# A change to a kernel

A Trainium2 kernel in Tile. Each change is traced through the code before it is run; then its result is given, and at the end why.

## The inputs

From the reference program:

~~~python
D_MODEL = 2048
BATCH = 1
SEQ = 512
DEPTH = 1
CHUNK = 64
PLE_DIM = 256
EPS = 1e-6
A_HEADS = 8
A_HEAD_DIM = 128
A_WIDTH = A_HEADS * A_HEAD_DIM
IDX_HEADS = 16
IDX_DIM = 64
TOPK_MAX = 256
R_HEADS = 8
R_KEY_DIM = 128
R_VAL_DIM = 128
R_WIDTH = R_HEADS * R_VAL_DIM
ROPE_BASE = 10000.0
N_BUCKETS = 32
MAX_DISTANCE = 128
SPLITS = (A_WIDTH, A_WIDTH, A_WIDTH, A_WIDTH,
          IDX_HEADS * IDX_DIM, IDX_DIM, IDX_HEADS,
          R_HEADS * R_KEY_DIM, R_HEADS * R_KEY_DIM,
          R_WIDTH, R_WIDTH,
          D_MODEL, D_MODEL)
IN_WIDTH = int(sum(SPLITS))
SPLIT_POINTS = tuple(int(s) for s in np.cumsum(SPLITS)[:-1])
kernel_name = 'hybrid_dsa_retention_gated_block'
_drawn_inputs = setup_inputs
def setup_inputs(seed: int = 0) -> dict:
    key = jax.random.key(seed)
    ks = jax.random.split(key, 14)
    f32 = jnp.float32
    x = jax.random.normal(ks[0], (BATCH, SEQ, D_MODEL), f32)
    p = jax.random.normal(ks[1], (DEPTH, BATCH, SEQ, PLE_DIM), f32)
    offsets = jax.random.randint(ks[2], (BATCH, 1), 0, 64) * CHUNK
    positions = (offsets + jnp.arange(SEQ)[None, :]).astype(jnp.int32)
    w_in = jax.random.normal(ks[3], (DEPTH, D_MODEL, IN_WIDTH), f32) * D_MODEL ** -0.5
    norm_gain = 1.0 + 0.02 * jax.random.normal(ks[4], (DEPTH, D_MODEL), f32)
    w_a_out = jax.random.normal(ks[5], (DEPTH, A_WIDTH, D_MODEL), f32) * A_WIDTH ** -0.5
    w_b_out = jax.random.normal(ks[6], (DEPTH, R_WIDTH, D_MODEL), f32) * R_WIDTH ** -0.5
    w_o = jax.random.normal(ks[7], (DEPTH, D_MODEL, D_MODEL), f32) * D_MODEL ** -0.5
    ret_gn_gain = 1.0 + 0.02 * jax.random.normal(ks[8], (DEPTH, R_WIDTH), f32)
    w_ple = jax.random.normal(ks[9], (DEPTH, PLE_DIM, D_MODEL), f32) * PLE_DIM ** -0.5
    w_ple_gate = jax.random.normal(ks[10], (DEPTH, D_MODEL, D_MODEL), f32) * D_MODEL ** -0.5
    rel_bias = 0.5 * jax.random.normal(ks[11], (N_BUCKETS, A_HEADS), f32)
    final_gain = 1.0 + 0.02 * jax.random.normal(ks[12], (D_MODEL,), f32)
    return {'x': x, 'p': p, 'positions': positions, 'w_in': w_in, 'norm_gain': norm_gain,
            'w_a_out': w_a_out, 'w_b_out': w_b_out, 'w_o': w_o, 'ret_gn_gain': ret_gn_gain,
            'w_ple': w_ple, 'w_ple_gate': w_ple_gate, 'rel_bias': rel_bias,
            'final_gain': final_gain}
def setup_inputs(seed=0):
    import zlib
    import numpy as np
    out = dict(_drawn_inputs(seed))
    spreads = {}
    factors = {'norm_gain': 4.383, 'ret_gn_gain': 8.0, 'rel_bias': 3.247, 'final_gain': 2.908}
    for name, (base, spread) in spreads.items():
        noise = np.random.default_rng([zlib.crc32(name.encode()), seed]).standard_normal(out[name].shape)
        drawn = base * np.exp(spread * noise) if base else spread * noise
        out[name] = __import__('jax').numpy.asarray(drawn.astype(out[name].dtype))
    for name, factor in factors.items():
        out[name] = (out[name] * factor).astype(out[name].dtype)
    return out
~~~

## The kernel

This version passes the check below. Parts that the changes do not touch are left out, as marked.

~~~python
import collections
import contextlib
import heapq
import math
import concourse.bass as bass
import concourse.tile as tile
from concourse import mybir
F32 = mybir.dt.float32
F32R = mybir.dt.float32r
BF = mybir.dt.bfloat16
I32 = mybir.dt.int32
AF = mybir.ActivationFunctionType
OP = mybir.AluOpType
L = 512
# ... lines 15 to 19 left out
NEG = -1e30
TOFF = [0, 128, 384, 768]
# ... lines 22 to 29 left out
def block_kernel(tc, xT, pT, posb, posq, w_in, w_v, w_ik, w_a, w_b, w_o, w_ple, w_gate,
                 w_gt, w_pt, fgb, tab, gains, cst, dec, out, out_a, out_b):
    nc = tc.nc
    pe, dve, act, pool, sp = nc.tensor, nc.vector, nc.scalar, nc.gpsimd, nc.sync
    with contextlib.ExitStack() as ctx:
        cp = ctx.enter_context(tc.tile_pool(name="consts", bufs=1))
        up = ctx.enter_context(tc.tile_pool(name="slots", bufs=U_BUFS))
        bp = ctx.enter_context(tc.tile_pool(name="big", bufs=BIG_BUFS))
        wp = ctx.enter_context(tc.tile_pool(name="weights", bufs=W_BUFS))
        sm = ctx.enter_context(tc.tile_pool(name="small", bufs=8))
        pp = ctx.enter_context(tc.tile_pool(name="psum", bufs=8, space=bass.MemoryType.PSUM))
        dp = ctx.enter_context(tc.tile_pool(name="dram", bufs=1, space=bass.MemoryType.DRAM))
        if MANUAL:
            ctx.enter_context(tc.manual_schedule())
        def U(name, dt=F32):
            return up.tile([128, L], dt, name=name, tag="u")
        def B(name, dt=F32):
            return bp.tile([128, 1280], dt, name=name, tag="b")
        def P(name):
            return pp.tile([128, L], F32, name=name, tag="p")
# ... lines 50 to 58 left out
        state = {"raw": 0, "split": 0, "rate": BG_RATE}
        in_raws = set()
        def raw(src, k0, nk, cols, plus=None):
            raws.append((src, k0, nk, cols, plus))
            return len(raws) - 1
        def block(src, chunks, cols=128):
            ids, k0 = [], 0
            for nk in chunks:
                ids.append(len(units))
                units.append((raw(src, k0, nk, cols), None, nk, cols))
                k0 += nk
            return ids
        def block_pair(s1, s2):
            b11, b12, b21, b22 = (s1, 0), (s2, 0), (s1, 8), (s2, 8)
            first = len(units)
            t = raw(*b12, 8, 128, b22)
            w11, w21, w22 = (raw(*b, 8, 128) for b in (b11, b21, b22))
            for r, plus in ((t, b11), (w11, b12), (w21, None), (w22, None), (t, w21), (t, None), (w11, None)):
                units.append((r, plus, 8, 128))
            return list(range(first, first + 7))
        def view(t, nk, cols):
            return t.rearrange("p a c -> p (a c)")[:, 0:nk * cols].rearrange("p (a c) -> p a c", c=cols)
        def add_block(r, b):
            src, k0 = b
            pool.dma_start(out=raw_tiles[r], in_=src[:, k0:k0 + 8, :], accum_op=OP.add)
        def load_to(n):
            need = max((u[0] for u in units[:n]), default=-1) + 1
            while state["raw"] < need:
                i = state["raw"]
                src, k0, nk, cols, plus = raws[i]
                if nk * cols <= L and i < 4:
                    t = U("wraw4").rearrange("p (a c) -> p a c", c=128)
                else:
                    t = wp.tile([128, 8, 128], F32, name="wraw", tag="wraw", bufs=RAW_BUFS)
                sp.dma_start(view(t, nk, cols), src[:, k0:k0 + nk, :])
                raw_tiles[i] = t
                if plus is not None:
                    add_block(i, plus)
                state["raw"] += 1
        def split_to(n):
            while state["split"] < min(n, len(units)):
                i = state["split"]
# ... lines 101 to 105 left out
                if i in in_raws:
                    t = wp.tile([128, 2, 512], F32R, name="whl", tag="wraw", bufs=RAW_BUFS)
                    h, l = t[:, 0:1], t[:, 1:2]
                elif nk * cols == L:
                    h, l = (U(n, F32R).rearrange("p (a c) -> p a c", c=cols) for n in ("wh4", "wl4"))
                else:
                    h, l = (view(wp.tile([128, 8, 128], F32R, name=n, tag=n), nk, cols) for n in ("wh", "wl"))
                act.activation(h, raw, AF.Copy)
                def rest(r=r, plus=plus, l=l, raw=raw, h=h):
                    if unfinished.pop(r, None) is None:
# ... lines 116 to 119 left out
                    elif plus is not None:
                        add_block(r, plus)
                unfinished[r] = rest
                later(1, rest)
                loaded[i] = (h, l)
                state["split"] += 1
        todo = collections.deque()
# ... lines 127 to 129 left out
        def later(n, f):
            if n <= 0:
                return f()
            tick[1] += 1
            heapq.heappush(soon, (tick[0] + n, tick[1], f))
        def step():
# ... lines 136 to 138 left out
            f = todo.popleft() if todo else None
            if f is not None:
# ... lines 141 to 143 left out
        def drain():
            while todo or soon:
                step()
        def ksteps(ids):
            return [(i, k) for i in ids for k in range(units[i][2])]
        def gemms(jobs, ahead=None, order=None, each=None):
            pss = [P(j[4]) for j in jobs]
            seqs = [ksteps(j[0]) for j in jobs]
            late = order is not None
            order = order or range(len(seqs[0]))
            for s in order:
                for ps, seq, (_, w, parts, c, _) in zip(pss, seqs, jobs):
                    i, k = seq[s]
                    if k == 0:
                        split_to(i + (ahead or AHEAD) - (late and s > 0))
# ... lines 159 to 162 left out
                    pe.matmul(o, h[:, k, w], a, start=(s == order[0]), stop=False)
                    pe.matmul(o, h[:, k, w], b, start=False, stop=False)
                    pe.matmul(o, l[:, k, w], a, start=False, stop=(s == order[-1]))
                    step()
                if each is not None:
                    each(s)
            return pss
        ALL = slice(0, L)
        def gemm(ids, parts, name, c=ALL, order=None):
# ... lines 172 to 182 stand in the diff
                f(t, x, y)
                done(t[:, LO], t[:, HI], i, c)
            def last():
                copy("e3", p)
                out(dve.tensor_sub, p, E["pv"], 1, HI)
                out(dve.tensor_add, r, E["e3"], 1, LO)
            after = {
                0: lambda: copy("pv", v),
                1: lambda: copy("e1", p),
                2: lambda: out(dve.tensor_sub, q, E["e1"], 0, LO),
                4: lambda: copy("e2", p),
                5: lambda: out(dve.tensor_sub, v, E["e2"], 0, HI),
                6: last,
            }
            banks = (v, p, q, r, p, v, p)
            runs = [(n, range(8), True) for n in range(7)]
            if late:
                runs[0:2] = [(n, range(7), False) for n in (0, 1)] + [(n, (7,), True) for n in (0, 1)]
            count = 0
            for n, ks, end in runs:
                i, o = ids[n], banks[n]
                if ks[0] == 0:
                    split_to(i + AHEAD - (late and n == 1))
                    load_to(i + AHEAD + LOADS)
                parts = (1, 0) if n in (4, 6) else (0, 1)
                for part in parts:
                    w, c = loaded[i][part], (ALL, LO)[part]
                    for k in ks:
                        pe.matmul(o[:, c], w[:, k], X[PRODUCTS[n]][k][:, c], start=(n < 4 and part == 0 and k == 0),
                                  stop=(part == parts[1] and k == 7), skip_group_check=True)
                        count += 1
                        if count % 2 == 0:
# ... lines 215 to 220 stand in the diff
            def parts(n, k, src, sign=1.0):
                t = U(name + n, F32R)
                act.activation(t[:, LO], src, AF.Copy, scale=sign)
                if sign > 0:
# ... lines 225 to 234 stand in the diff
                dve.tensor_sub(t2[:, LO], x[:, LO], x[:, HI])
                dve.tensor_sub(t1[:, LO], x[:, HI], y[:, HI])
                dve.tensor_sub(t1[:, HI], x[:, LO], t1[:, LO])
                dve.tensor_sub(t2[:, HI], y[:, LO], t1[:, HI])
            def one(k, i):
                if i == 0:
                    parts("a11", k, lo(k)[:, LO], -1.0)
                    parts("a12", k, hi(k)[:, LO])
                elif i == 1:
                    sums(k)
                    parts("s3", k, T[k][1][:, LO])
                elif i == 2:
                    parts("s1", k, T[k][0][:, LO])
                    parts("s2", k, T[k][0][:, HI])
                else:
                    parts("s4", k, T.pop(k)[1][:, HI])
                    parts("a22", k, hi(k)[:, HI])
            return X, one
        X_STEPS = 4
        K8 = (8, 8)
        col = lambda g, m: w_in[g + m]
        AQ, AK, AZ, IQ, RQ, RK, RZ, GA, GB = 0, 8, 16, 24, 32, 40, 48, 56, 72
        u_ik = block(w_ik, (2, 2, 4, 4, 4), 208)
        u_iq = [None] + [block(col(IQ, m), K8) for m in range(1, 8)]
        u_rv, u_av = ([block(w_v[i], (2,) * 8, 512) for i in g] for g in ((0, 1), (2, 3)))
        u_r, u_g = [], []
        for h in range(NH):
            u_r.append(block_pair(col(RQ, h), col(RK, h)))
            for n in (2 * h, 2 * h + 1):
                g, m = ((GB, 2 * n), (GA, 2 * n - 16))[n >= 8]
                u_g.append(block_pair(col(g, m), col(g, m + 1)))
        u_rz = [block_pair(col(RZ, m), col(RZ, m + 1)) for m in range(0, NH, 2)]
        u_qk = [block_pair(col(AQ, h), col(AK, h)) for h in range(NH)]
        u_az = [block_pair(col(AZ, h), col(AZ, h + 1)) for h in range(0, NH, 2)]
        u_wb = [block(w_b[m], (8,)) for m in range(16)]
        PAIRED = [m + 8 * i for m in range(8) for i in range(2)]
# ... lines 271 to 277 stand in the diff
        sp.dma_start(g_sb, gains)
        ng, fg, gn = g_sb[:, 0:16], g_sb[:, 16:32], g_sb[:, 32:40]
        xs = []
        for k in range(KT):
            if k in (1, 2, 4, 8, 12):
                load_to(state["raw"] + 1)
            if k < 10:
                t = U("xk")
                sp.dma_start(t, xT[:, k, :])
                xs.append(t)
            elif k % 2 == 0:
                t = B("xk2")
                sp.dma_start(t[:, 0:1024].rearrange("p (a c) -> p a c", a=2), xT[:, k:k + 2, :])
                xs += [t[:, 0:512], t[:, 512:1024]]
        cs = cp.tile([128, 130], F32, name="cs")
        ident, invf, halfpi = cs[:, 0:128], cs[:, 128:129], cs[:, 129:130]
# ... lines 294 to 312 stand in the diff
        wact = cp.tile([128, 16], F32, name="wact")
        act.activation(wact, mhalf, AF.Copy)
        ps_w = P("ps_warm")
        for i in range(WARM):
            pe.matmul(ps_w, warm[:, 0:128], warm, start=(i == 0), stop=(i == WARM - 1))
        def x_split(k):
            h = U("hh", F32R)
            l = U("hl", F32R)
            act.activation(h, xs[k], AF.Copy, scale=ng[:, k:k + 1])
            dve.scalar_tensor_tensor(l, xs[k], ng[:, k:k + 1], h.bitcast(F32), op0=OP.mult, op1=OP.subtract)
            hparts.append((h, l))
        def rstd_nat(name, ts=range(NT)):
            ps = P("ps_ms")
            for t in ts:
                pe.matmul(ps[:, t:t + 1], acc[0][:, tok(t)], ones[:, 0:1], start=True, stop=True)
            r = cp.tile([128, NT], F32, name=name)
# ... lines 329 to 332 left out
        def bcast(r, name, ts=range(NT)):
# ... lines 334 to 338 left out
            act.activation(o[:, c], ps[:, c], AF.Copy)
# ... lines 340 to 346 left out
        sp.dma_start(cs, cst)
        sp.dma_start(pos_i, posb)
        sp.dma_start(posq_i, posq)
        sp.dma_start(tb, tab)
        for k in range(2, KT):
            todo.append(lambda k=k: x_split(k))
            if k in (4, 5):
                todo.append(None)
            if k == 11:
                todo.extend([None] * 5)
        for k in range(KT):
            todo.extend([lambda k=k: rms_acc(xs[k], k), None])
        ps_ikw, ps_iq0 = gemms([(u_ik, slice(0, 80), hparts, ALL, "ps_ikw"),
                                (u_ik, slice(80, 208), hparts, slice(128, L), "ps_iq")], 2)
        def iq_split(ps):
            ta = U("ta", F32R)
            tz = U("tz", F32R)
            act.activation(ta[0:64, 128:], ps[0:64, 128:], AF.Copy)
            act.activation(tz[64:128, 128:], ps[64:128, 128:], AF.Copy)
# ... lines 366 to 368 left out
        R = {}
        kraw = U("kraw")
        act.activation(kraw[:80, :], ps_ikw[:80, :], AF.Copy)
        ix = iq_split(ps_iq0)
        def f_sum():
            dve.tensor_add(acc[0], acc[0], acc[1])
        def f_rnat():
            R["nat"] = rstd_nat("r_nat")
            acc[0] = acc[1] = None
            r2w = cp.tile([128, NT], F32, name="r2w")
            dve.tensor_mul(r2w, R["nat"], R["nat"])
            dve.tensor_scalar(r2w, r2w, 2.0 ** -5, None, op0=OP.mult)
            R["r2w"] = r2w
        wq = cp.tile([128, NT, 16], F32, name="wq")
        def f_keys1():
# ... lines 384 to 389 left out
            for t in range(NT):
                c = slice(128 * t, 128 * t + 64)
                dve.tensor_scalar(kn[:, c], ps[:, c], R["nat"][:, t:t + 1], None, op0=OP.mult)
                dve.tensor_scalar(wq[:, t, :], ps[:, 128 * t + 64:128 * t + 80], R["r2w"][:, t:t + 1], None,
# ... lines 394 to 399 left out
            R["k"] = kn, kmv, krs
        def f_keys2():
            kn, kmv, krs = R["k"]
# ... lines 403 to 408 left out
            R["kd"] = kd
        def f_keys3():
            ps = P("ps_kT")
            for t in range(NT):
                pe.transpose(ps[:, tok(t)], R["kd"][:, tok(t)], ident)
            ikh = U("ikh", F32R)
            ikl = U("ikl", F32R)
            act.activation(ikh, ps, AF.Copy)
            dve.tensor_sub(ikl, ps, ikh.bitcast(F32))
            R["ik"] = ikh, ikl
        relf = U("relf")
        thr = cp.tile([128, 128], F32, name="thr")
        d3 = cp.tile([128, 3, 32], BF, name="d3")
        def f_bcast():
            R["b"] = bcast(R["nat"], "r_b")[0]
        def f_pos():
            rel_i = U("rel_i", I32)
            pool.tensor_tensor(rel_i, pos_i, pos_i[:, 0:1].to_broadcast([128, L]), op=OP.subtract)
# ... lines 427 to 430 left out
            dl = cp.tile([128, 32], F32, name="dl")
# ... lines 432 to 436 left out
        def f_rope1():
# ... lines 438 to 443 left out
            R["ang"], R["kk"] = ang, kk
        def f_turns(i):
            ang = R["ang"]
            for c in (PI_A, PI_B, PI_C, PI_D)[2 * i:2 * i + 2]:
                dve.scalar_tensor_tensor(ang, R["kk"], -c, ang, op0=OP.mult, op1=OP.add)
            if i:
                dve.tensor_scalar(ang, ang, PI_CLAMP, -PI_CLAMP, op0=OP.min, op1=OP.max)
        def f_rope2():
            ang = R["ang"]
# ... lines 453 to 456 left out
            act.activation(ct, ang, AF.Sin, scale=-1.0, bias=halfpi)
            dve.tensor_scalar(st[0:64, :], st[0:64, :], -1.0, None, op0=OP.mult)
            R["ct"], R["st"] = ct, st
        N3 = [None] * 3
        todo.extend(N3 * 3 + [f_sum] + N3 * 3 + [f_rnat] + N3 * 3 + [f_bcast, None, f_keys1] + N3 * 3 + [f_keys2] + N3 * 2 + [f_keys3] + N3 * 2)
        later(80, f_pos)
        later(96, f_rope1)
        later(104, lambda: f_turns(0))
        later(112, lambda: f_turns(1))
        later(120, f_rope2)
        def index_score(n, lhsT, t):
            ikh, ikl = R["ik"]
# ... lines 469 to 473 left out
            rl = U("relu")
            act.activation(rl[:, :ln], ps[:, :ln], AF.Relu)
            if n == 0 and t == 1:
                R["isc"] = B("isc")
            a = R["isc"][:, IOFF[t]:IOFF[t] + ln]
            if n == 0:
                dve.tensor_scalar(a, rl[:, :ln], wq[:, t, n:n + 1], None, op0=OP.mult)
            else:
                dve.scalar_tensor_tensor(a, rl[:, :ln], wq[:, t, n:n + 1], a, op0=OP.mult, op1=OP.add)
        def index_tile(m, ix):
            todo.extend(N3)
            for s in range(2):
                for t in range(1, NT):
                    todo.append(lambda s=s, t=t: index_score(2 * m + s, ix[s], t))
        index_tile(0, ix)
# ... lines 489 to 496 stand in the diff
            dve.memset(mneg[:, 0:128], 0.0)
            dve.memset(mneg[0:64, 64:128], NEG)
        todo.append(f_masks)
        state["rate"] = BG_RATES[0]
        def topk_round(t, last):
            a = R["isc"][:, IOFF[t]:IOFF[t] + 128 * (t + 1)]
            m8 = S("m8", 8)
# ... lines 504 to 516 stand in the diff
            t, gs = b
            ln = 128 * (t + 1)
            if i == 0:
                bias_e[b] = bp.tile([128, 2560], BF, name="mk", tag="b")
            q = 4 * gs[i // 4] + i % 4
            dve.tensor_scalar(bias_e[b][:, ln * i:ln * i + ln], relf[:, :ln], thr[:, q:q + 1], None, op0=OP.is_ge)
        def bias_mm(b):
            t, gs = b
# ... lines 525 to 534 left out
        def bias_out(b, ps):
# ... lines 536 to 538 left out
            act.activation(e[:, :ln * len(gs)], ps[:, :ln * len(gs)], AF.Copy)
            for n, g in enumerate(gs):
                dst = bass.AP(tensor=scr.tensor, offset=scr.offset + 16 * (g % 8) * 1280 + TOFF[t],
                              ap=[[1280, 16], [128 * 1280, NH], [1, ln]])
                later(4 * n, lambda dst=dst, n=n: act.dma_start(dst, e[:, ln * n:ln * n + ln]))
# ... lines 544 to 546 left out
        hd = dp.tile([56, 128, L], F32, name="hd")
        x_at = {(n, k): hd[8 * i + k] for i, n in enumerate(PRODUCTS) for k in range(8)}
        xn = {}
        def xn_load(k):
            for i in (k, k + 8):
                xn[i] = U("xn")
                sp.dma_start(xn[i], xT[:, i, :])
        def xn_norm(k):
            for i in (k, k + 8):
                dve.scalar_tensor_tensor(xn[i], xn[i], ng[:, i:i + 1], R["b"], op0=OP.mult, op1=OP.mult)
        _, h_step = combos(lambda k: xn[k], lambda k: xn[k + 8], "h", lambda n, k: x_at[n, k])
        bg.append(lambda: xn_load(0))
        for k in range(8):
            if k < 7:
                bg.append(lambda k=k: xn_load(k + 1))
            bg.append(lambda k=k: xn_norm(k))
            bg.extend([lambda k=k, i=i: h_step(k, i) for i in range(X_STEPS)])
        for r in range(16):
            for t in range(1, NT):
                bg.append(lambda r=r, t=t: topk_round(t, r == 15))
        bg.append(mask_store)
        banks = [(t, tuple(range(8 * t + g, 8 * t + g + n))) for t, n in enumerate((4, 2, 1, 1)) for g in range(0, 8, n)]
        for n in range(0, len(banks), 2):
            two = banks[n:n + 2]
            bg.extend([lambda b=b, i=i: bias_mask(b, i) for b in two for i in range(4 * len(b[1]))])
            bg.append(lambda two=two: later(6, lambda: bias_banks(two)))
        def split(src, name, lag=0):
            h = U(name + "h", F32R)
            l = U(name + "l", F32R)
            later(lag, lambda: act.activation(h, src, AF.Copy))
            later(lag and lag + 1, lambda: dve.tensor_sub(l, src, h.bitcast(F32)))
            return h, l
# ... lines 579 to 582 left out
        def values(ids, name, each=lambda s: None):
            pss = [P("ps_vn") for _ in range(NT)]
            seq = ksteps(ids)
            for s, (i, k) in enumerate(seq):
# ... lines 587 to 596 left out
                each(s)
            return pss
        def normal(ps, name, t, dt=F32):
            v = U(name, dt)
            act.activation(v, ps, AF.Copy, scale=R["nat"][:, t:t + 1])
            return v
        yd, bd, zd, qd, kd = (dp.tile([NH, 128, L], F32, name=n) for n in ("yd", "bd", "zd", "qd", "kd"))
        vd = dp.tile([2, 7, 128, L], F32, name="vd")
        rd = dp.tile([2, NT, 128, L], F32, name="rd")
        def retention(h):
# ... lines 607 to 609 left out
            sp.dma_start(dect[:, 0:257], dec[:, h, :])
            sp.dma_start(rv.rearrange("p (t c) -> p t c", t=NT), rd[h // 4, :, :, hc].rearrange("t p c -> p t c"))
            ct, st = R["ct"], R["st"]
            E = {}
            def rotate(i, o):
                E[i] = o
                b = U("rb")
                act.activation(b[0:64, :], o[64:128, :], AF.Copy)
                act.activation(b[64:128, :], o[0:64, :], AF.Copy)
                later(3, lambda: dve.tensor_mul(o, o, ct))
                later(5, lambda: dve.tensor_mul(b, b, st))
                later(7, lambda: dve.tensor_add(o, o, b))
                if i:
                    for n, f in steps:
                        later(n, f)
# ... lines 625 to 637 left out
            def turn(src, n):
                ps = P("ps_t")
                for t in range(n):
                    pe.transpose(ps[:, tok(t)], src[:, tok(t)], ident)
                return ps[:, 0:128 * n]
            def keys(i):
                if i == 0:
                    E["pk"] = turn(E[1], 3)
                else:
                    E["kn"] = U("kn")
                    act.activation(E["kn"][:, 0:384], E["pk"], AF.Copy, scale=dect[:, 256:257])
            def states(i):
# ... lines 650 to 653 left out
                elif i == 1:
                    E["s"] = U("state")
                    act.activation(E["s"][:, 0:128], E["ps"][:, 0:128], AF.Copy)
# ... lines 657 to 679 left out
            def scale():
# ... lines 681 to 683 left out
                    dve.tensor_scalar(yn[:, tok(t)], E["py"][:, tok(t)], mv[:, 2 * t:2 * t + 1], rs[:, t:t + 1],
                                      op0=OP.subtract, op1=OP.mult)
# ... lines 686 to 725 left out
        def gate_pair(ids, finish):
            t = B("go")
            outs = [t[:, 0:512], t[:, 512:1024]]
            have = [0, 0]
            def done(c0, c1, i, q):
                o = outs[i]
                dve.tensor_add(o[:, q], c0, c1)
                have[i] += 1
                if have[i] == 2:
                    later(1, lambda: finish(i, o))
            gemm_pair(ids, Xh, done)
        def to(dst, func):
# ... lines 738 to 766 left out
        def attention_head(h):
# ... lines 768 to 771 left out
            def loads():
                for n, d in (("aq", qd), ("ak", kd)):
                    E[n] = U(n)
                    sp.dma_start(E[n], d[h])
                E["bm"] = B("bm")
                sp.dma_start(E["bm"], scr[h])
            def mask():
                pool.dma_start(out=E["bm"], in_=mnd, accum_op=OP.add)
            def values_load():
                if h % 4 == 0:
                    av[:] = [U("av", F32R) for _ in range(6)] + [U("av3")]
                    for i, t in enumerate(av):
                        sp.dma_start(t.bitcast(F32) if i < 6 else t, vd[h // 4, i])
                E["v"] = av[0:6:2], av[1:6:2], av[6]
            def parts(n):
                E[n + "s"] = split(E[n], n)
            def logits(t):
# ... lines 789 to 794 left out
                lg = E["bm"][:, TOFF[t]:TOFF[t] + ln]
                dve.tensor_tensor_reduce(out=lg, in0=ps[:, :ln], in1=lg, scale=1.0, scalar=-3e38,
                                         op0=OP.add, op1=OP.max, accum_out=mx[:, t:t + 1])
            def exps():
                nm = S("nm", 4)
                dve.tensor_scalar(nm, mx, -1.0, None, op0=OP.mult)
                for t in range(NT):
                    lg = E["bm"][:, TOFF[t]:TOFF[t] + 128 * (t + 1)]
                    act.activation(lg, lg, AF.Exp, bias=nm[:, t:t + 1], accum_out=sums[:, t:t + 1])
            def normalize():
                ri = S("ri", 4)
                dve.reciprocal(ri, sums)
                for t in range(NT):
                    lg = E["bm"][:, TOFF[t]:TOFF[t] + 128 * (t + 1)]
                    act.activation(lg, lg, AF.Copy, scale=ri[:, t:t + 1])
            def turn(i):
# ... lines 811 to 813 left out
                for n, (j, t) in enumerate(js):
                    pe.transpose(ps[:, tok(n)], E["bm"][:, TOFF[t] + 128 * j:TOFF[t] + 128 * j + 128], ident)
            def high(i):
                if i == 0:
                    E["p"] = B("pth", F32R), B("ptl", F32R)
                n = (512, 384, 256)[i]
                act.activation(E["p"][0][:, JOFF[i]:JOFF[i] + n], E["pt", i][:, 0:n], AF.Copy)
                if i == 1:
                    E["p3"] = U("p3")
                    act.activation(E["p3"][:, 0:128], E["pt", i][:, 384:512], AF.Copy)
# ... lines 824 to 829 left out
            def outs(n):
# ... lines 831 to 833 left out
                for i in range(3 * n, min(3 * n + 3, len(seq))):
# ... lines 835 to 837 left out
                    else:
                        pe.matmul(po[:, 128 * j:], E["v"][a][j][:, hc], E["p"][b][:, JOFF[j]:JOFF[j] + L - 128 * j],
                                  start=(i == 0), stop=(i == len(seq) - 1))
                if n == 3:
                    E["oT"] = U("oT")
                    act.activation(E["oT"], po, AF.Copy)
            def gate(i):
                if i == 0:
                    E["z"] = U("z")
                    sp.dma_start(E["z"], zd[h])
                elif i == 1:
                    dve.tensor_mul(E["z"], E["z"], E["oT"])
                else:
                    aparts.append(split(E["z"], "a"))
            steps = [(-18, loads), (-8, mask), (-5, lambda: parts("aq")), (-4, lambda: parts("ak")), (4, values_load)]
            steps += [(n, lambda t=t: logits(t)) for t, n in enumerate((6, 7, 8, 9))]
            steps += [(10, exps), (13, normalize), (15, lambda: gate(0))]
            steps += [(19, lambda i=i: turn(i)) for i in range(3)]
            steps += [(n, lambda i=i: high(i)) for i, n in enumerate((20, 20, 21))]
            steps += [(n, lambda i=i: low(i)) for i, n in enumerate((21, 21, 22))]
            steps += [(n, lambda i=i: outs(i)) for i, n in enumerate((25, 25, 27, 27))]
# ... lines 859 to 861 left out
        def b_load(h):
            t = U("bk")
            sp.dma_start(t, bd[h])
            later(25, lambda: bparts.append(split(t, "b", 1)))
        for n in range(NH // 2):
            if n == NH // 2 - 1:
                while bg:
                    bg.popleft()()
                for h in range(NH):
                    later(4 + 3 * h, lambda h=h: b_load(h))
                heads = [attention_head(h) for h in range(NH)]
                later(38, heads[0].pop(0)[1])
            gate_pair(u_az[n], to(zd[2 * n:2 * n + 2], AF.Silu))
        gates = collections.deque()
        def gate_load(m):
            if m < 16:
                gates.append(U("sg"))
                sp.dma_start(gates[-1], sgb[m])
        gate_load(0)
        gate_load(1)
        for h in range(NH):
            for n, f in heads[h]:
                later(max(n + HEAD * h + 10, 0), f)
        def project_b(m):
            gate_load(m + 2)
            pw = gemm(u_wb[m], bparts, "ps_w")
            s = gates.popleft()
            dve.tensor_mul(s, pw, s)
            later(4, lambda: sp.dma_start(mbs[m], s))
# ... lines 891 to 893 left out
        Xm, x_step = combos(lambda k: merged[k], lambda k: merged[k + 8], "m")
        for m in PAIRED:
            t = B("sm")
            s, o = t[:, 0:512], t[:, 512:1024]
            sp.dma_start(s, sga[m])
            sp.dma_start(o, mbs[m])
            merged[m] = o
            pw = gemm(u_wa[m], aparts, "ps_w")
            dve.tensor_mul(s, pw, s)
            dve.tensor_add(o, o, s)
            if m >= 8:
                todo.extend([lambda k=m - 8, i=i: x_step(k, i) for i in (1, 0, 2, 3)])
# ... lines 906 to 935 stand in the diff
            if m % 4 == 0:
                split_to(i + AHEAD)
                load_to(i + AHEAD + LOADS)
            h, l = loaded[i]
            ps = P("ps_pw")
            for k in range(2):
                a, b = pparts[k]
                w = 2 * (m % 4) + k
                pe.matmul(ps, h[:, w], a, start=(k == 0), stop=False)
                pe.matmul(ps, h[:, w], b, start=False, stop=False)
                pe.matmul(ps, l[:, w], a, start=False, stop=(k == 1))
                step()
            t = U("pw")
            act.activation(t, ps, AF.Copy)
# ... lines 950 to 981 stand in the diff
        def b_rms():
            ps = P("ps_mb")
            pe.matmul(ps[:, 0:1], acc[0][:, C3], ones[:, 0:1], start=True, stop=True)
            dve.tensor_scalar(r3[:, 2:3], ps[:, 0:1], 1.0 / D, EPS, op0=OP.mult, op1=OP.add)
        def turn_r():
            ps = P("ps_rn")
# ... lines 988 to 995 stand in the diff
                if k == 0:
                    split_to(i + AHEAD)
                    load_to(i + AHEAD + LOADS)
                h, l = loaded[i]
                c = C3 if natural else A
                a, b = parts[s][0][:, c], parts[s][1][:, c]
                first, last = s == 0, s == len(seq) - 1
                for ps, j in zip(pss, ms):
# ... lines 1004 to 1007 left out
                    else:
                        pe.matmul(ps[:, A], h[:, k, tok(j)], a, start=first, stop=False)
                        pe.matmul(ps[:, A], h[:, k, tok(j)], b, start=False, stop=False)
                        pe.matmul(ps[:, A], l[:, k, tok(j)], a, start=False, stop=last)
                    step()
        pgs = [P("ps_pg") for _ in range(4)]
        wide(u_t[0], rparts, pgs, range(4), False)
        sg = [U("sg") for _ in range(4)]
        for j in range(4):
            act.activation(sg[j][:, A], pgs[j][:, A], AF.Sigmoid)
        for j in range(4):
            pw = P("ps_pw")
            wide(u_t[1], pparts, [pw], [j], False)
            y = ys[MF + j]
            dve.tensor_mul(sg[j][:, A], pw[:, A], sg[j][:, A])
            (pool if j % 2 else dve).tensor_add(y[:, A], y[:, A], sg[j][:, A])
            act.activation(sg[j][:, A], y[:, A], AF.Square)
        for j in range(4):
            dve.tensor_add(acc[0][:, A], acc[0][:, A], sg[j][:, A])
            y = ys[MF + j]
            act.activation(y[:, A], y[:, A], AF.Copy, scale=fg[:, MF + j:MF + j + 1])
        F = {}
        def a_rms():
            F["ra"] = rstd_nat("ra", range(3))
        def a_bc():
            F["ba"] = bcast(F["ra"], "ba", range(3))
# ... lines 1034 to 1045 stand in the diff
        wide(u_t[0], rparts, [pg], [0], True)
        s = U("sg")
        act.activation(s, pg, AF.Sigmoid)
        wide(u_t[1], pparts, [pw], [0], True)
        drain()
        sq = U("sq")
        for i in range(2):
            c = slice(256 * i, 256 * i + 256)
            dve.tensor_mul(s[:, c], pw[:, c], s[:, c])
            dve.tensor_add(s[:, c], s[:, c], rn[:, c])
            act.activation(sq[:, c], s[:, c], AF.Square, accum_out=r3[:, i:i + 1])
# ... lines 1057 to 1059 left out
        rl = cp.tile([128, 1], F32, name="rl")
        pool.tensor_tensor(rl, e, mhalf[:, 0:1], op=OP.pow)
        dve.tensor_mul(s, s, fgn)
        bb = [P("ps_b3") for _ in range(2)]
        for b in bb:
            pe.matmul(b[:, 0:128], rl.to_broadcast([128, 128]), ident, start=True, stop=True)
        act.activation(s, s, AF.Copy, scale=rl)
        sp.dma_start(out_b, s)
        b3 = U("b3")
        act.activation(b3[:, 0:128], bb[0][:, 0:128], AF.Copy)
        for q in range(MF // 4):
            o = U("yo")
            for i in range(4):
                m = 4 * q + i
                if i == 3:
                    pool.tensor_mul(o[:, tok(i)], ys[m][:, C3], b3[:, 0:128])
                else:
# ... lines 1077 to 1086 stand in the diff
BG_RATE = 4
BG_RATES = (2, 20, 9)
HEAD = 13
WARM = 10
MANUAL = True
THR = [None, -90, -63, -45, -31, -22, -15, -11, -7, -6, -5, -4, -3, -2, -1, 0,
       1, 2, 3, 4, 5, 6, 7, 8, 12, 16, 23, 32, 46, 64, 91]
ROW = [15, 14, 13, 12, 11, 10, 9, 8, 7, 6, 5, 4, 3, 2, 1, 0,
       17, 18, 19, 20, 21, 22, 23, 24, 25, 26, 27, 28, 29, 30, 31]
def _layout(x, p, positions, w_in, norm_gain, w_a_out, w_b_out, w_o, ret_gn_gain,
# ... lines 1097 to 1099 left out
    def tiles(w, c=128):
# ... lines 1101 to 1106 left out
    o["xT"] = np.ascontiguousarray(np.asarray(x)[0].T.reshape(KT, 128, L).transpose(1, 0, 2))
    o["pT"] = np.ascontiguousarray(np.asarray(p)[0, 0].T.reshape(2, 128, L).transpose(1, 0, 2))
    pos = np.asarray(positions)[0]
    o["posb"] = np.ascontiguousarray(np.broadcast_to(pos[None, :], (128, L)))
# ... lines 1111 to 1121 left out
    o["w_gate"] = tiles(np.asarray(w_ple_gate)[0])
    o["w_gt"] = tiles(np.asarray(w_ple_gate)[0][:, 1536:], 512)
    o["w_pt"] = tiles(np.asarray(w_ple)[0][:, 1536:], 512)
    o["fgb"] = np.ascontiguousarray(np.broadcast_to(np.asarray(final_gain)[None, 1536:], (128, 512)))
# ... lines 1126 to 1151 left out
OUTS = {"y": (128, MF, L), "ya": (128, 16 - MF, 384), "yb": (128, 512)}
# ... lines 1153 to 1158 left out
def kernel(**inputs):
# ... lines 1160 to 1164 left out
    args = [nc.dram_tensor(n, a.shape, mybir.dt.from_np(a.dtype), kind="ExternalInput").ap()
            for n, a in arrays.items()]
    for n, shape in OUTS.items():
        args.append(nc.dram_tensor(n, shape, F32, kind="ExternalOutput").ap())
# ... lines 1169 to 1172 left out
~~~

## The check

Each version is built for the chip and then run in the instruction-level simulator with its race detector on. The run must end, and the outputs must be finite and agree with the reference within bounds. A version can fail by a data race, a semaphore race, a deadlock, NaN or inf, wrong values, a read of memory that it has not written, or a refusal by the build. The simulator fills memory that was never written with NaN and refuses most reads of bytes that still belong to an earlier tile. Tile gives a tile its slot at its first write; tiles of one tag take their slots in the order in which the code first writes them, while other ready work may be reordered; a deadlock over slots is found when the kernel is built. The race detector takes semaphore waits and drains, with what follows from them, as order. Queue order serves between TensorE's matmuls and transposes, except in the row-tile case below; on another engine it does not order a compute instruction's write after an earlier compute instruction's read, whatever the distance. It also counts as data races, when nothing orders them, two engines on one PSUM bank and 32-partition quadrant, reads included; two matmuls from different row tiles of one tiling mode into one bank and quadrant; and two Pool instructions in which different Q7 cores both read or both write the same 16 partitions, the cores being counted from each operand's start partition. A wait on an engine's compute instruction covers its earlier compute instructions. Most reads of SBUF or PSUM bytes last written under another tensor's name are refused, padding included.

## Change 1, to the kernel above

~~~diff
--- before.py
+++ after.py
@@ -172,11 +172,17 @@
             return gemms([(ids, slice(0, 128), parts, c, name)], order=order)[0]
         LO, HI = slice(0, 256), slice(256, 512)
         PRODUCTS = ("s3", "a11", "a12", "s4", "s2", "a22", "s1")
-        def gemm_pair(ids, X, done, late=False):
+        def gemm_pair(ids, X, done, late=False, each=None, e_raw=False):
             p, v, q, r = (P("ps_" + n) for n in ("p", "v", "q", "r"))
             E = {}
             def copy(n, src):
-                E[n] = U(n)
+                if not e_raw:
+                    E[n] = U(n)
+                else:
+                    j = ("pv", "e1", "e2", "e3").index(n)
+                    if j % 2 == 0:
+                        E["t", j // 2] = wp.tile([128, 2, 512], F32, name="e", tag="wraw", bufs=RAW_BUFS)
+                    E[n] = E["t", j // 2][:, j % 2, :]
                 act.activation(E[n], src, AF.Copy)
             def out(f, x, y, i, c):
                 t = U("e_t")
@@ -215,6 +221,8 @@
                             step()
                 if end and n in after:
                     after[n]()
+                if end and each is not None:
+                    each(n)
         def combos(lo, hi, name, keep=None):
             X = {n: [None] * 8 for n in PRODUCTS}
             T = {}
@@ -225,10 +233,11 @@
                     dve.tensor_sub(t[:, HI], src, t[:, LO].bitcast(F32))
                 else:
                     dve.scalar_tensor_tensor(t[:, HI], src, sign, t[:, LO].bitcast(F32), op0=OP.mult, op1=OP.subtract)
-                if keep is None:
+                to = keep and keep(n, k)
+                if to is None:
                     X[n][k] = t
                 else:
-                    later(6, lambda: sp.dma_start(keep(n, k), t.bitcast(F32)))
+                    later(6, lambda: sp.dma_start(to, t.bitcast(F32)))
             def sums(k):
                 x, y = lo(k), hi(k)
                 t1, t2 = T[k] = U("t1"), U("t2")
@@ -271,7 +280,7 @@
         u_wa = {m: block(w_a[m], (8,)) for m in PAIRED}
         u_d = [block_pair(w_o[m], w_o[m + 8]) for m in range(8)]
         u_p = [block(w_ple[:, 8 * q:8 * q + 8], (8,)) for q in range(MF // 4)]
-        u_e = [block(w_gate[m], K8) for m in range(MF)]
+        u_e = [block_pair(w_gate[m], w_gate[m + 1]) for m in range(0, MF, 2)]
         u_t = block(w_gt[0], (2,) * 3 + (1,) * 10, 512), block(w_pt[0], (1, 1), 512)
         in_raws.update(u_t[0][3:3 + IN_RAWS])
         g_sb = cp.tile([128, 40], F32, name="g_sb")
@@ -294,19 +303,23 @@
         pos_i = U("pos_i", I32)
         posq_i = cp.tile([128, 128], I32, name="posq_i")
         tb = cp.tile([128, 65], F32, name="tb")
-        ones = cp.tile([128, 128], F32, name="ones")
+        ones = cp.tile([128, 16], F32, name="ones")
         dve.memset(ones, 1.0)
         mhalf = cp.tile([128, 16], F32, name="mhalf")
         dve.memset(mhalf, -0.5)
         hparts = []
         acc = [None, None]
+        acc_b = [None]
         def rms_acc(src, k, c=ALL):
-            sq = U("sq")
-            act.activation(sq[:, c], src, AF.Square)
             i = k % 2
             if acc[i] is None:
-                acc[i] = sq
+                if i == 0 or acc_b[0] is None:
+                    acc_b[0] = B("acc")
+                acc[i] = acc_b[0][:, L * i:L * i + L]
+                act.activation(acc[i][:, c], src, AF.Square)
             else:
+                sq = U("sq")
+                act.activation(sq[:, c], src, AF.Square)
                 (pool, dve)[i].tensor_add(acc[i][:, c], acc[i][:, c], sq[:, c])
         warm = U("warm", BF)
         dve.memset(warm, 0.0)
@@ -489,8 +502,9 @@
         for m in range(1, 8):
             ix = iq_split(gemm(u_iq[m], hparts, "ps_iq", slice(128, L)))
             index_tile(m, ix)
-        mneg = cp.tile([128, 1280], BF, name="mneg")
         def f_masks():
+            R["mneg"] = bp.tile([128, 2560], BF, name="mneg", tag="b")
+            mneg = R["mneg"]
             for t in range(1, NT):
                 o = IOFF[t] + 128 * t + 64
                 dve.memset(R["isc"][0:64, o:o + 64], -3.2e38)
@@ -504,13 +518,13 @@
             dve.max(m8, a)
             dve.match_replace(out=a, in_to_replace=m8, in_values=a, imm_value=-3.39e38)
             if last:
-                dve.tensor_scalar(mneg[:, TOFF[t]:TOFF[t] + 128 * (t + 1)], a, -3.3e38, NEG,
+                dve.tensor_scalar(R["mneg"][:, TOFF[t]:TOFF[t] + 128 * (t + 1)], a, -3.3e38, NEG,
                                   op0=OP.is_gt, op1=OP.mult)
         scr = dp.tile([NH, 128, 1280], F32, name="scr")
         mnd = dp.tile([128, 1280], F32, name="mnd")
         def mask_store():
             t = B("mf")
-            dve.tensor_copy(t, mneg)
+            dve.tensor_copy(t, R["mneg"][:, 0:1280])
             later(20, lambda: sp.dma_start(mnd, t))
         bias_e = {}
         def bias_mask(b, i):
@@ -906,30 +920,50 @@
         rt = {}
         rparts = [None] * 16
         pparts = []
-        def r_split(m):
-            rparts[m] = split(rt[m], "r", 1)
+        rr = dp.tile([16, 128, L], F32, name="rr")
+        rq = dp.tile([7 * R_KEPT, 128, L], F32, name="rq")
+        r_at = {(n, k): rq[R_KEPT * i + k] for i, n in enumerate(PRODUCTS) for k in range(R_KEPT)}
+        Xr, r_step = combos(lambda k: rt[k], lambda k: rt[k + 8], "r", lambda n, k: r_at.get((n, k)))
+        def r_store(m):
+            for i in (m, m + 8):
+                sp.dma_start(rr[i], rt[i])
+        def r_parts(k, gap):
+            for i in (1, 0, 2, 3):
+                todo.append(lambda i=i: r_step(k, i))
+                todo.extend([None] * gap)
+        def r_load(n, k):
+            Xr[n][k] = U("r" + n, F32R)
+            sp.dma_start(Xr[n][k].bitcast(F32), r_at[n, k])
+        def r_loads(n):
+            for k in range(R_KEPT):
+                later((9, 24, 40)[max(n - 4, 0)] + k, lambda k=k: r_load(PRODUCTS[n], k))
+        def p_load(k):
+            t = U("pk")
+            sp.dma_start(t, pT[:, k, :])
+            later(18, lambda: pparts.append(split(t, "p", 1)))
         for m in range(8):
-            if m < 5:
-                x2 = B("x2")
-                xc = x2[:, 0:512], x2[:, 512:1024]
-            else:
-                xc = U("x1"), U("x2")
+            x2 = B("x2")
+            xc = x2[:, 0:512], x2[:, 512:1024]
             for i in range(2):
                 sp.dma_start(xc[i], xT[:, m + 8 * i, :])
                 rt[m + 8 * i] = xc[i]
             def done(c0, c1, i, q, xc=xc):
                 dve.tensor_add(xc[i][:, q], xc[i][:, q], c0)
                 dve.tensor_add(xc[i][:, q], xc[i][:, q], c1)
+            if m:
+                todo.extend([None] * 4)
+                if m <= R_KEPT:
+                    r_parts(m - 1, 6)
+                todo.append(lambda m=m: r_store(m - 1))
             if m == 7:
-                todo.extend([None] * 24)
                 for k in range(2):
-                    t = U("pk")
-                    sp.dma_start(t, pT[:, k, :])
-                    todo.append(lambda t=t: pparts.append(split(t, "p", 1)))
-                todo.extend([None] * 20)
-            gemm_pair(u_d[m], Xm, done, late=(m == 0))
-        R_ORDER = [k + 8 * i for i in range(2) for k in range(7)] + [7, 15]
-        todo.extend([lambda k=k: r_split(k) for k in R_ORDER])
+                    later(26 + k, lambda k=k: p_load(k))
+                later(30, lambda: r_parts(6, 2))
+            gemm_pair(u_d[m], Xm, done, late=(m == 0), each=r_loads if m == 7 else None)
+        todo.extend([None] * 3)
+        r_parts(7, 0)
+        todo.append(lambda: r_store(7))
+        r_parts(5, 0)
         pws = []
         for m in range(MF):
             i = u_p[m // 4][0]
@@ -950,32 +984,53 @@
             pws.append(t)
         ys = []
         A, C3 = slice(0, 384), slice(384, 512)
-        rn, fgn = U("rn"), U("fgn")
-        sp.dma_start(fgn, fgb)
         ypair = {}
-        def residual(m):
-            if m < 6:
-                y = U("y")
+        def finish_y(m, s, r):
+            y = pws[m]
+            dve.tensor_mul(y, y, s)
+            pool.tensor_add(y, y, r)
+            later(4, lambda: rms_acc(y, m))
+            later(5, lambda: act.activation(y, y, AF.Copy, scale=fg[:, m:m + 1]))
+            ys.append(y)
+        def r_again(k, big):
+            t = B("rl") if big else None
+            src = (t[:, 0:L], t[:, L:2 * L]) if big else (U("rl"), U("rl"))
+            for i in range(2):
+                sp.dma_start(src[i], rr[k + i])
+            return src
+        def r_split(m, src):
+            rparts[m] = split(src, "r", 1)
+        def r_back(m):
+            if m < MF:
+                src = r_again(m, False)
             else:
-                if m % 2 == 0:
-                    ypair[m // 2] = B("y2")
-                y = ypair[m // 2][:, L * (m % 2):L * (m % 2) + L]
-            h, l = rparts[m]
-            pool.tensor_add(y, h.bitcast(F32), l.bitcast(F32))
-            ys.append(y)
-        def finish_y(m, s, pw, c):
-            y = ys[m]
-            dve.tensor_mul(s[:, c], pw[:, c], s[:, c])
-            dve.tensor_add(y[:, c], y[:, c], s[:, c])
-            rms_acc(y[:, c], m, c)
-            act.activation(y[:, c], y[:, c], AF.Copy, scale=fg[:, m:m + 1])
-        for m in range(MF):
-            pw = pws[m]
-            pg = gemm(u_e[m], rparts, "ps_pg", order=R_ORDER if m == 0 else None)
-            s = U("sg")
-            act.activation(s, pg, AF.Sigmoid)
-            residual(m)
-            finish_y(m, s, pw, ALL)
+                ypair[m // 2] = t = B("y2")
+                src = t[:, 0:L], t[:, L:2 * L]
+                for i in range(2):
+                    sp.dma_start(src[i], rr[m + i])
+                ys.extend(src)
+            for i in range(2):
+                later(R_BACK + 4 * i, lambda i=i: r_split(m + i, src[i]))
+        for n in range(MF // 2):
+            t = B("go")
+            outs = t[:, 0:512], t[:, 512:1024]
+            rl = {}
+            have = [0, 0]
+            def done(c0, c1, i, q, n=n, outs=outs, rl=rl, have=have):
+                o = outs[i]
+                dve.tensor_add(o[:, q], c0, c1)
+                have[i] += 1
+                if have[i] == 2:
+                    later(1, lambda: act.activation(o, o, AF.Sigmoid))
+                    later(2, lambda: finish_y(2 * n + i, o, rl["r"][i]))
+            later(20, lambda n=n, rl=rl: rl.update(r=r_again(2 * n, True)))
+            if n == MF // 2 - 1:
+                for j in range(8):
+                    later(R_BACK_AT[j], lambda j=j: r_back(2 * j))
+            gemm_pair(u_e[n], Xr, done, e_raw=True)
+        pparts.clear()
+        for k in range(2):
+            later(12 + k, lambda k=k: p_load(k))
         r3 = cp.tile([128, 3], F32, name="r3")
         def b_sum():
             dve.tensor_add(acc[0], acc[0], acc[1])
@@ -988,8 +1043,9 @@
             for j in range(4):
                 pe.transpose(ps[:, tok(j)], ys[MF + j][:, C3], ident)
             act.activation(rn, ps, AF.Copy)
-        todo.extend([lambda j=j: residual(MF + j) for j in range(4)])
-        todo.extend([None] * 6 + [b_sum] + [None] * 5 + [b_rms, None, None, turn_r])
+        rn, fgn = U("rn"), U("fgn")
+        sp.dma_start(fgn, fgb)
+        todo.extend([None] * 24 + [b_sum] + [None] * 5 + [b_rms, None, None, turn_r])
         def wide(ids, parts, pss, ms, natural):
             seq = ksteps(ids)
             for s, (i, k) in enumerate(seq):
@@ -1034,12 +1090,11 @@
         def a_out(m):
             e, b = (pool, F["ba"][0]) if m in (0, 3, 6, 9, 12) else (dve, F["ba"][1])
             e.tensor_mul(ys[m][:, A], ys[m][:, A], b[:, A])
-            if m < 6:
+            if m < MF:
                 sp.dma_start(out[:, m, A], ys[m][:, A])
             elif m % 2:
                 t = ypair[m // 2][:, 0:2 * L].rearrange("p (a c) -> p a c", a=2)
-                o = out[:, m - 1:m + 1, A] if m < MF else out_a[:, m - MF - 1:m - MF + 1, :]
-                sp.dma_start(o, t[:, :, A])
+                sp.dma_start(out_a[:, m - MF - 1:m - MF + 1, :], t[:, :, A])
         todo.extend([None] * 5 + [a_rms] + [None] * 3 + [a_bc])
         todo.extend([lambda m=m: (a_out(m), a_out(m + 1)) for m in range(0, 16, 2)])
         pg, pw = P("ps_tg"), P("ps_tw")
@@ -1077,10 +1132,13 @@
                     dve.tensor_mul(o[:, tok(i)], ys[m][:, C3], bb[1][:, 0:128])
             sp.dma_start(out[:, 4 * q:4 * q + 4, C3], o.rearrange("p (a c) -> p a c", a=4))
 MF = 12
-U_BUFS = 68
+U_BUFS = 70
 BIG_BUFS = 5
 W_BUFS = 3
 RAW_BUFS = 7
+R_KEPT = 5
+R_BACK = 16
+R_BACK_AT = [9 + 7 * j for j in range(8)]
 IN_RAWS = 2
 AHEAD = 3
 LOADS = 5
~~~

### Trace

1. Hunks in diff order.
- `gemm_pair` gains `each` and `e_raw`. With `e_raw`, the four PSUM copies live in two `wraw` tiles instead of four `u` slots.
- `each(n)` is called at the end of each product.
- In `combos`, `keep` may now return None for a single (n, k).
- `u_e` becomes six `block_pair`s over 12 feature tiles.
- `ones` shrinks to [128,16]. The accumulators become halves of one `B` tile.
- `mneg` moves from the consts pool to tag `b`.
- The combined r operands are built by `r_step`. Five k rows go to DRAM `rq`, and r itself goes to DRAM `rr`.
- `p_load` replaces the direct p loads.
- The gate phase uses `gemm_pair(u_e[n], Xr, ...)`. `finish_y` works in place on `pws[m]`, and `r_back` reloads r for the tail.
- `rn` and `fgn` move down, and `residual` goes away.
- `a_out` tests `m < MF`.
- Constants: `U_BUFS` is 70, `R_KEPT` 5, `R_BACK` 16, `R_BACK_AT` 9 + 7j.

2. `copy` with `e_raw`. "pv" is j=0 and makes tile 0, half 0; "e1" is half 1. "e2" is j=2 and makes tile 1, half 0; "e3" is half 1. The order of calls is pv (product 0), e1 (1), e2 (4), e3 (6), so each tile exists before its second half is written. The slices are [128,512] F32, the same shape as the source bank, and ScalarE may read PSUM. Legal.

3. Do the `wraw` slots still suffice? A `block_pair` has four raws, and loads run up to eight units ahead, while a copy tile takes one of seven slots. Releases come from the splits, which proceed with the weight order. The lines that release raws (101 to 119) are partly left out, so no cycle can be shown from the printed text. This stays open, with no finding.

4. `keep` change. `to = keep and keep(n, k)`: for the "m" operands `keep` is None, so `X[n][k] = t` as before. For "h", `x_at[n, k]` always exists. For "r", `r_at.get` gives an AP for k below 5 and None for k = 5, 6, 7. The lambda's `to` is local to `parts`, so each call keeps its own.

5. Are all `Xr[n][k]` filled? For k = 5, 6, 7, `r_parts(5,0)`, `r_parts(6,2)` and `r_parts(7,0)` fill them. For k = 0..4, `r_parts(m-1, 6)` for m = 1..5 stores them, and `each=r_loads` on the last pair reloads them, product by product. Products 0..3 use delay 9+k; products 4, 5 and 6 use 9, 24 and 40. All are registered during u_d[7] and land in u_d[7] itself, inside the 36 `step()` calls of the 12 `pws` tiles (3 per m) or early in the gate phase. Product 6 has tick 56+40+4 = 100 from the start of u_d[7]. The gate phase starts at 56+36 = 92, and "s1" is needed 48 steps later. Filled in time.

6. `ones` [128,16]: the visible uses take `ones[:, 0:1]` only. The body of `bcast` is left out.

7. Accumulators. For k=0, `acc_b[0] = B("acc")`, and `acc[0]` is columns 0..511. For k=1, i is 1 and `acc_b[0]` is already set, so `acc[1]` is columns 512..1023. After `f_rnat` both are None, and y tile 0 (i = 0) makes a new `B` tile, so no stale half is reused. First writes are by ScalarE `Square`, before any add.

8. `mneg` in tag `b`. `f_masks` makes it. `topk_round` writes the ranges for t = 1..3, and `f_masks` memsets columns 0..127 for t=0. `mask_store` reads 0:1280, which is 128+256+384+512. All are written.

9. `rr`. `r_store(m)` writes rows m and m+8; `r_store(7)` is queued after `r_parts(7,0)`. `r_again(2n, True)` reads rows 2n and 2n+1 at 20 steps into each pair. Row 7, stored by the last `r_store`, is first read in pair 3. `r_back(6)` is in pair 5. Every row is written before it is read.

10. `done` in the gate phase. Its defaults bind `n`, `outs`, `rl` and `have`, and `i` and `o` are locals of the call, so the late lambdas see the right ones. Output 0 completes with `5: lambda: out(dve.tensor_sub, v, E["e2"], 0, HI)`. Output 1 completes in `last`, after product 6.

11. Who fills the list `ys`, and in which order? `finish_y` ends with `ys.append(y)`, and `r_back` for m >= MF does `ys.extend(src)`. Both depend on the tick. In one `gemm_pair`, each product has 2 parts × 8 k = 16 matmuls and calls `step()` on every second one, making 8 steps. Product 5 ends at step 48 and product 6 at step 56.

12. For the first pair, n = 0 with start tick T: output 0 is complete at T+48 and `finish_y(0)` runs at T+50. Output 1 is complete at T+56 and `finish_y(1)` at T+58, which is 2 ticks into pair 1. A middle pair, n = 3, appends 6 and then 7 in the same way. Up to here the list stays in order.

13. For the last pair, n = 5, with start T: `later(R_BACK_AT[j], lambda j=j: r_back(2 * j))` has j = 0..7 at T+9, 16, 23, 30, 37, 44, 51, 58. For j ≤ 5, m ≤ 10 is below MF and `ys` is untouched. For j = 6, `r_back(12)` at T+51 runs `ys.extend(src)`. At that moment `ys` holds tiles 0..10, since `finish_y(9)` ran at T+2 and `finish_y(10)` at T+50. Tile 11 is not there.

14. For j = 7, `r_back(14)` is at T+58. `finish_y(11)` is registered at T+56 with delay 2, so also T+58. The heap key is `(tick[0] + n, tick[1], f)`, and the r_back entry was pushed first with the smaller counter, so it goes first. The list becomes 0..10, r12, r13, r14, r15, y11.

15. Could the left-out lines of `step` (136 to 138) alter this? `later` sets the key as due tick and serial. For tile 11 to be appended first, an entry due at T+51 would have to run after one that is registered only at T+56, five steps later. The scheme of due ticks leaves no room for that.

16. Effects. `y = ys[MF + j]` for j = 0..3 now picks r13, r14, r15 and y11 instead of r12..r15. `turn_r` transposes those same tiles into `rn`, so `yb` gets the wrong residual features. The A-part gate contributions are added to tiles shifted by one. `a_out(11)` sends `ys[11]`, which is r12, to `out[:, 11, A]`. These tiles are all finite and written, and the shapes agree ([128,512] views), so neither the build nor the read checks object.

17. Remaining places. Tag `b` at the end holds acc, go, rl and two y2 tiles, five in all, equal to `BIG_BUFS`. The previous go and rl die with their `finish_y` at tick 2 or so of the next pair. `pparts.clear()` runs after the pw products; the new splits come at about step 12+18+k+1, before `wide(u_t[1], ...)`, which follows the 13 or more k chunks of `wide(u_t[0])`.

18. Weighing. The order of `ys` is fixed by program construction, so the misindexing is certain on every schedule. The slot question in step 3 is possible only. The forecast is a run that ends with finite but wrong `y`, `ya` and `yb`.

Verdict before the run: it gives wrong values (chance of passing: 9 in 100).

### Result

The version deadlocked.

~~~text
DeadlockException: Deadlock detected!
Tile sg_16954 (needed by I-16958, InstActivation from kernel.py::1073) is waiting for a slot of tag 'u' of pool 'slots' (bufs=70); all of that tag's slots are held by fgn_16630, ph_16797, ph_16802, pl_16798, pl_16803, pw_15233, pw_15251, pw_15272, pw_15289, pw_15318, pw_15339, pw_15348, pw_15359, pw_15377, pw_15390, pw_15399, pw_15408, rh_16477, rh_16490, rh_16504, rh_16522, rh_16536, rh_16556, rh_16570, rh_16592, rh_16607, rh_16644, rh_16664, rh_16684, rh_16702, rh_16722, rh_16740, rh_16756, rl_16478, rl_16491, rl_16505, rl_16523, rl_16537, rl_16557, rl_16571, rl_16593, rl_16608, rl_16645, rl [cut]
Tile ps_tg_17010 (needed by I-17012, InstMatmult from kernel.py::1061) is waiting for a slot of tag 'p' of pool 'psum' (bufs=8); all of that tag's slots are held by ps_pg_16632, ps_pg_16633, ps_pg_16634, ps_pg_16635, ps_pw_16962, ps_pw_16972, ps_pw_16982, ps_pw_16992.
If the tiles on a line above must be live at the same time, raise bufs= for their tag or give some of them another tag.
  line 1227, in kernel: with tile.TileContext(nc) as tc:
~~~

## Trying a fix

The first message line says `sg_16954`, needed by I-16958 at line 1073, finds all 70 `u` slots held. The list is cut. It shows `fgn`, four p parts, twelve `pw` tiles and sixteen `rh`. Sixteen low parts, `rn` and twenty `wh4`/`wl4` tiles likely complete it: 1+4+12+16+16+1+20 = 70. `finish_y` sets it off: it keeps all twelve `pws` as y, where only six y tiles used `u`. The four `sg` tiles would make 74 against 70; the natural `wide` would free `rparts`, but it waits for the bank of the PSUM line, and the eight `ps_pg` and `ps_pw` tiles there wait for `sg`. Four more `u` slots cost 8192 bytes per partition, too much. Tag `b` has room: `go` and `rl` are dead. Steps 13 and 14 also stand: `ys.extend(src)` precedes tile 11, so `ys` must be keyed by tile number.

~~~diff
--- before.py
+++ after.py
@@ -983,5 +983,5 @@
             act.activation(t, ps, AF.Copy)
             pws.append(t)
-        ys = []
+        ys = {}
         A, C3 = slice(0, 384), slice(384, 512)
         ypair = {}
@@ -992,5 +992,5 @@
             later(4, lambda: rms_acc(y, m))
             later(5, lambda: act.activation(y, y, AF.Copy, scale=fg[:, m:m + 1]))
-            ys.append(y)
+            ys[m] = y
         def r_again(k, big):
             t = B("rl") if big else None
@@ -1009,5 +1009,5 @@
                 for i in range(2):
                     sp.dma_start(src[i], rr[m + i])
-                ys.extend(src)
+                ys[m], ys[m + 1] = src
             for i in range(2):
                 later(R_BACK + 4 * i, lambda i=i: r_split(m + i, src[i]))
@@ -1069,5 +1069,6 @@
         pgs = [P("ps_pg") for _ in range(4)]
         wide(u_t[0], rparts, pgs, range(4), False)
-        sg = [U("sg") for _ in range(4)]
+        sg2 = [B("sg2") for _ in range(2)]
+        sg = [sg2[j // 2][:, L * (j % 2):L * (j % 2) + L] for j in range(4)]
         for j in range(4):
             act.activation(sg[j][:, A], pgs[j][:, A], AF.Sigmoid)
~~~

Tag `b` then holds `acc`, two `y2` and two `sg2` tiles, five of five, with no more SBUF. Tag `u` stays at 70 until the natural `wide` finishes with `rparts` one by one, which frees slots for `bcast` and the last `sg`. The keyed `ys` restores tiles 11 to 15. The risks are a left-out tile in either full tag and a race or wrong value that the deadlock hid; both tags have no spare slot, yet the counts agree. Chance of passing: 77 in 100.

The patched version passed the check.

The run confirms that the slots now suffice and that the build and checks pass; the patched version was not run on a chip. The patch cures both faults without undoing the change. `sg2` uses up the last two slots of `b`. Calling four more `u` slots "too much" was said without the sum, but the printed lines bear it out: 74 × 2048 + 5 × 5120 + 7 × 4096 + 6 × 4096 = 230,400 bytes, over the 224 KiB of a partition. That `bcast` takes a `u` slot was a guess. No run tested the keyed `ys` alone.

## Why change 1 failed

The rule comes from Tile's slots: tiles of one tag that are live together may not outnumber its `bufs`. Before the change only six y tiles were in `u` and the others were in `B("y2")`, and the 68 slots of its `U_BUFS` sufficed.

The second rule is Python's: a list index is the order of appending, and `later` makes that the order of the ticks. Before the change `residual(m)` appended in feature order. With `ys` keyed by tile, the order no longer matters.

On a chip. The build stops while the instructions are being ordered, so no program exists and nothing reaches a chip.

The trace in hindsight. Step 17 went wrong. It added up tag `b` to `BIG_BUFS` and never did the same for tag `u`, although `y = pws[m]` had moved six long-lived tiles into it. Step 5 also miscounted. The `pws` loop calls `step()` once per k, so it makes two steps per m and 24 in all, not 36. The gate phase then starts at tick 80, and its "s1" product at 128 still follows the last load at 100, so that step's conclusion holds.

The printed code gave the sum: 32 r parts, 4 p parts, 12 `pw` tiles, `rn`, `fgn` and 20 weight tiles fill the 70 slots before the first `sg` tile is written. The change put six more y tiles into `u` and moved one live accumulator out of it, against two more slots.

Step 16 said the build would not object, and step 18 called the misindexing certain on every schedule; the build ended before any value existed. The order fault of steps 13 and 14 looks sound on the printed lines, but was not run by itself. The patched version lacks it, since `ys[m] = y` is keyed by feature tile.

To carry over. When a change keeps an intermediate tile alive as the result in place of a tile from another pool, recount the live slots of its tag at the fullest point, weight tiles of that tag included, and compare with the old total and `bufs`.
